# A change to a kernel

A Trainium2 kernel in raw Bass. Each change is traced through the code before it is run; then its result is given, and at the end why.

## The inputs

From the reference program:

~~~python
D_MODEL = 1024
BATCH = 1
SEQ = 1024
DEPTH = 2
DEC_BATCH = 8
DEC_SEQ = 1
PAST_LEN = 4096
PAGE_SIZE = 128
N_META = 16
N_A_LAYERS = DEPTH // 2
N_B_LAYERS = DEPTH - N_A_LAYERS
POOL_WINDOWS = (2, 4, 8, 16)
N_POOL_GROUPS = len(POOL_WINDOWS)
POOL_GROUP = D_MODEL // N_POOL_GROUPS
POOL_HIST = max(POOL_WINDOWS) - 1
N_HEADS = 8
QK_NOPE = 128
QK_ROPE = 64
V_HEAD = 128
Q_LORA = 384
KV_LORA = 256
ROPE_THETA = 10000.0
D_FF = -(-8 * D_MODEL // (3 * 256)) * 256
ALPHA = (2 * DEPTH) ** 0.25
BETA = (8 * DEPTH) ** -0.25
Q_BLOCK = 128
LN_EPS = 1e-5
RMS_EPS = 1e-6
SM_SCALE = (QK_NOPE + QK_ROPE) ** -0.5
kernel_name = "yoco_pool_mla_decoder_step"
_drawn_inputs = setup_inputs
def setup_inputs(seed: int = 0) -> dict:
    key = jax.random.key(seed)
    ks = jax.random.split(key, 24)
    n_pages = PAST_LEN // PAGE_SIZE
    n_used = DEC_BATCH * n_pages
    n_pool_pages = n_used + n_used // 4
    def nrm(k, shape, scale):
        return jax.random.normal(k, shape, jnp.float32) * scale
    page_table = jax.random.permutation(ks[5], n_pool_pages)[:n_used].reshape(DEC_BATCH, n_pages).astype(jnp.int32)
    return {
        'x_prompt': nrm(ks[0], (BATCH, SEQ, D_MODEL), 1.0),
        'x_sample': nrm(ks[1], (DEC_BATCH, DEC_SEQ, D_MODEL), 1.0),
        'state_pool': nrm(ks[2], (N_A_LAYERS, DEC_BATCH, POOL_HIST, D_MODEL), 1.0),
        'cache_ckv': nrm(ks[3], (n_pool_pages, PAGE_SIZE, KV_LORA), 1.0),
        'cache_kpe': nrm(ks[4], (n_pool_pages, PAGE_SIZE, QK_ROPE), 1.0),
        'page_table': page_table,
        'meta_tokens': nrm(ks[6], (N_META, D_MODEL), 1.0),
        'ln_g': 1.0 + nrm(ks[7], (DEPTH, 2, D_MODEL), 0.01),
        'ln_b': nrm(ks[8], (DEPTH, 2, D_MODEL), 0.01),
        'pool_w': nrm(ks[9], (N_A_LAYERS, N_POOL_GROUPS, POOL_GROUP, POOL_GROUP), POOL_GROUP ** -0.5 * BETA),
        'pool_scale': 1.0 + nrm(ks[10], (N_A_LAYERS, D_MODEL), 0.1),
        'w_gate': nrm(ks[11], (DEPTH, D_MODEL, D_FF), D_MODEL ** -0.5),
        'w_up': nrm(ks[12], (DEPTH, D_MODEL, D_FF), D_MODEL ** -0.5),
        'w_down': nrm(ks[13], (DEPTH, D_FF, D_MODEL), D_FF ** -0.5 * BETA),
        'wq_a': nrm(ks[14], (N_B_LAYERS, D_MODEL, Q_LORA), D_MODEL ** -0.5),
        'q_norm': 1.0 + nrm(ks[15], (N_B_LAYERS, Q_LORA), 0.01),
        'wq_b': nrm(ks[16], (N_B_LAYERS, Q_LORA, N_HEADS * (QK_NOPE + QK_ROPE)), Q_LORA ** -0.5),
        'wo': nrm(ks[17], (N_B_LAYERS, N_HEADS * V_HEAD, D_MODEL), (N_HEADS * V_HEAD) ** -0.5 * BETA),
        'wkv_a': nrm(ks[18], (D_MODEL, KV_LORA + QK_ROPE), D_MODEL ** -0.5),
        'kv_norm': 1.0 + nrm(ks[19], (KV_LORA,), 0.01),
        'wkv_b': nrm(ks[20], (KV_LORA, N_HEADS, QK_NOPE + V_HEAD), KV_LORA ** -0.5),
    }
def setup_inputs(seed=0):
    import zlib
    import numpy as np
    out = dict(_drawn_inputs(seed))
    spreads = {}
    factors = {'cache_ckv': 5.899,
     'cache_kpe': 8.0,
     'ln_g': 2.744,
     'ln_b': 2.685,
     'q_norm': 8.0,
     'kv_norm': 5.781}
    for name, (base, spread) in spreads.items():
        noise = np.random.default_rng([zlib.crc32(name.encode()), seed]).standard_normal(out[name].shape)
        drawn = base * np.exp(spread * noise) if base else spread * noise
        out[name] = __import__('jax').numpy.asarray(drawn.astype(out[name].dtype))
    for name, factor in factors.items():
        out[name] = (out[name] * factor).astype(out[name].dtype)
    return out
~~~

## The kernel

This version passes the check below. Parts that the changes do not touch are left out, as marked.

~~~python
from contextlib import ExitStack
import numpy as np
import concourse.bass as bass
from concourse import mybir
from concourse.alu_op_type import AluOpType as ALU
F32 = mybir.dt.float32
F32R = mybir.dt.float32r
I32 = mybir.dt.int32
ACT = mybir.ActivationFunctionType
AX = mybir.AxisListType
P = 128
BANK = 512
# ... lines 13 to 99 left out
class Sems:
    STAGES = ("mix", "ffn0", "att", "ffn1")
    def __init__(self, ctx, nc, tiles, steps):
# ... lines 103 to 105 left out
        every.update({n: 2 * tiles + 1 for n in ("turned", "turned_hi", "turned_lo")})
        every.update(gain_in=32, norm_steps=7 * rows + 2, unit_done=2 * rows, unit_taken=2 * rows)
# ... lines 108 to 117 left out
        before = self.STAGES[:self.STAGES.index(stage)]
# ... lines 119 to 941 left out
        else:
            runs.append([place, slot, 1])
    return runs
FILLS_BEFORE = [sum(len(fills_of(m % 8)) for m in range(n)) for n in range(65)]
RUNS_BEFORE = [0]
for _n in range(64):
    for _f in fills_of(_n % 8):
        RUNS_BEFORE.append(RUNS_BEFORE[-1] + len(runs_of(_f)))
def heads_sp(sp, k):
    s = k.s
    wq = k.wq_b[0].rearrange("(c p) e -> p c e", p=P)
    wkv = k.wkv_b.rearrange("(c p) h e -> p c h e", p=P)
    def load_own(h):
        sem = s["lat_raw_in%d" % (h % 2)]
        sp.dma_start(k.wn_raw(h), wq[:, :, k.head_q * h:k.head_q * h + P]).then_inc(sem, 16)
        sp.dma_start(k.wk_raw(h), wkv[:, :, h, 0:P]).then_inc(sem, 16)
    def load_rotary(j):
        for h in range(2):
            first = k.head_q * (2 * j + h) + P
            sp.dma_start(k.wr_raw(j)[:, :, h * k.rope:(h + 1) * k.rope], wq[:, :, first:first + k.rope])\
              .then_inc(s["lat_raw_in%d" % (2 + j % 2)], 16)
    def load_values(j):
        for c in range(2):
            sp.dma_start(k.wv_raw[:, c].rearrange("p (h e) -> p h e", h=2), wkv[:, c, 2 * j:2 * j + 2, P:2 * P])\
              .then_inc(s["wv_in"], 16)
    sp.wait_ge(s["lat_w_lo"], 8)
    load_rotary(0)
    load_own(0)
    load_values(0)
    load_own(1)
    load_rotary(1)
    sp.wait_ge(s["lat_ready"], latent_tasks(k))
    sp.dma_start(k.rope_cols[:, :, :], k.in_rope_cols.rearrange("p (c n) -> p c n", c=2)).then_inc(s["cols_in"], 16)
    for j in range(k.heads // 2):
        if 2 * j + 2 < k.heads:
            sp.wait_ge(s["wv_lo"], j + 1)
            load_values(j + 1)
            sp.wait_ge(s["sq_done"], 2 * j + 1)
            sp.wait_ge(s["own_w_lo"], 2 * (2 * j + 2))
            load_own(2 * j + 2)
            load_own(2 * j + 3)
            if 2 * j + 4 < k.heads:
                sp.wait_ge(s["wr_lo"], j + 1)
                load_rotary(j + 2)
    sp.wait_ge(s["own_w_lo"], 2 * k.heads)
    sp.wait_ge(s["sq_done"], k.heads)
    sp.wait_ge(s["sq_taken"], 6 * (k.heads // 2))
def split_own(eng, k, h, act):
    s = k.s
    for n, (raw, parts) in enumerate(((k.wn_raw(h), k.wn), (k.wk_raw(h), k.wk))):
        if act:
            if n == 0:
                eng.wait_ge(*s.at("lat_raw_in%d" % (h % 2), 32 + 32 * (h // 2 + 1)))
                if h:
                    last = max(v for u, v in k.unit_no.items() if u[0] in ("qn", "kn") and u[1] == h - 1)
                    eng.wait_ge(s["hd_unit_done"], last + 1)
            hi_part(eng, parts[:, 0], raw).then_inc(s["own_w_hi"], 1)
        else:
            eng.wait_ge(s["own_w_hi"], 2 * h + n + 1)
            lo_part(eng, parts[:, 1], raw, parts[:, 0]).then_inc(s["own_w_lo"], 1)
def split_rotary(eng, k, j, act):
    s = k.s
    if act:
        eng.wait_ge(s["lat_raw_in%d" % (2 + j % 2)], 32 + 32 * (j // 2 + 1))
        if j:
            eng.wait_ge(s["hd_unit_done"], k.unit_no["qp", j - 1, 1] + 1)
        hi_part(eng, k.wr[:, 0], k.wr_raw(j)).then_inc(s["wr_hi"], 1)
    else:
        eng.wait_ge(s["wr_hi"], j + 1)
        lo_part(eng, k.wr[:, 1], k.wr_raw(j), k.wr[:, 0]).then_inc(s["wr_lo"], 1)
def split_values(eng, k, j, act):
    s = k.s
    if act:
        eng.wait_ge(s["wv_in"], 32 * (j + 1))
        if j:
            eng.wait_ge(s["hd_unit_done"], k.unit_no["v", j - 1, 4] + 1)
        hi_part(eng, k.wv[:, 0], k.wv_raw).then_inc(s["wv_hi"], 1)
    else:
        eng.wait_ge(s["wv_hi"], j + 1)
        lo_part(eng, k.wv[:, 1], k.wv_raw, k.wv[:, 0]).then_inc(s["wv_lo"], 1)
# ... lines 1022 to 1028 stand in the diff
def unit_out(k, kind, h, t, bank):
    if kind == "qn":
        cols = slice(t * BANK, (t + 1) * BANK)
        return k.ps[:, bank, :], k.qn[:, h % 2, 0, cols], k.qn[:, h % 2, 1, cols]
    w = k.keys // 3
    cols = slice(t * w, (t + 1) * w)
    return k.ps[:, bank, 0:w], k.kn[:, h % 2, 0, cols], k.kn[:, h % 2, 1, cols]
def values_parts(k, j, t, bank):
    out = k.ps[:, bank, :].rearrange("p (b h e) -> p b h e", b=2, h=2)
    for h in range(2):
        v = k.v[:, :, values_slot(2 * j + h)]
        if t == 4:
            yield out[0:k.nm, 0, h, :], v[0:k.nm, 0, 0, :], v[0:k.nm, 1, 0, :]
        else:
            yield out[:, :, h, :], v[:, 0, 2 * t + 1:2 * t + 3, :], v[:, 1, 2 * t + 1:2 * t + 3, :]
def value_ops_before(k, j, t):
    return j * 10 + 2 * t
def heads_pe(pe, k):
    s = k.s
    pe.wait_ge(s["lat_lo"], latent_tasks(k))
    pe.wait_ge(s["extra_zero"], 8)
    def unit(kind, h, t, bank):
        out = k.ps[:, bank, :]
        if kind in ("qp", "qn"):
            if kind == "qp":
                pe.wait_ge(s["wr_lo"], h + 1)
            else:
                pe.wait_ge(s["own_w_lo"], 2 * h + 1)
            cols = slice(k.nm + t * BANK, k.nm + (t + 1) * BANK)
            w = k.wr if kind == "qp" else k.wn
            for c in range(3):
                mm = product(pe, out, [w[:, p, c, :] for p in range(2)], (k.lat[:, 0, 3 + c, cols], k.lat[:, 1, 3 + c, cols]),
                             c == 0, c == 2)
        elif kind == "kn":
            pe.wait_ge(s["own_w_lo"], 2 * h + 2)
            w0 = k.keys // 3
            cols = slice(t * w0, (t + 1) * w0)
            for c in range(2):
                mm = product(pe, out[:, 0:w0], [k.wk[:, p, c, :] for p in range(2)],
                             (k.lat[:, 0, c, cols], k.lat[:, 1, c, cols]), c == 0, c == 1)
        else:
            pe.wait_ge(s["wv_lo"], h + 1)
            for n, b in enumerate((2 * t + 1, 2 * t + 2) if t < 4 else (0,)):
                cols = slice(0, P) if b == 0 else slice(k.nm + (b - 1) * P, k.nm + b * P)
                for c in range(2):
                    mm = product(pe, out[:, 256 * n:256 * n + 256],
                                 (k.lat[:, 0, c, cols], k.lat[:, 1, c, cols]), [k.wv[:, p, c, :] for p in range(2)],
                                 c == 0, c == 1)
        mm.then_inc(s["hd_unit_done"], 1)
    def bank_left_by(h, kind, owner, t):
        pe.wait_ge(s["hd_unit_lo"], k.unit_no[kind, owner, t] + 1)
    def placed_units(h, n, place):
        for u in units_at(k, h, n, place):
            kind, owner, t, bank = u
            if h % 2 == 0:
                if (kind, t) == ("qp", 1):
                    bank_left_by(h, "v", h // 2, 4)
                elif (kind, t) == ("qn", 0):
                    bank_left_by(h, "kn", owner, 0)
                elif (kind, t) == ("qn", 1):
                    bank_left_by(h, *(("qp", h // 2 + 1, 1) if h + 2 < k.heads else ("v", h // 2, 4)))
                elif (kind, t) == ("kn", 1):
                    bank_left_by(h, "qn", owner, 0)
                elif (kind, t) == ("kn", 2):
                    bank_left_by(h, "kn", owner, 1)
            else:
                pair = (h + 1) // 2
                if (kind, t) == ("kn", 1):
                    bank_left_by(h, "kn", owner, 0)
                elif (kind, t) == ("kn", 2):
                    bank_left_by(h, "qn", owner, 1)
                elif (kind, t) == ("v", 0):
                    bank_left_by(h, "kn", h + 1, 1)
                elif (kind, t) == ("v", 1):
                    bank_left_by(h, "kn", h + 1, 2)
                elif (kind, t) == ("v", 2):
                    bank_left_by(h, "v", pair, 1)
                elif (kind, t) == ("v", 3):
                    bank_left_by(h, "v", pair, 2)
            unit(*u)
# ... lines 1109 to 1122 left out
    def sample_latent_queries(j):
        pe.wait_ge(s["sq_taken"], 6 * j + 1)
        pe.wait_ge(s["sq_copied"], 5 * j + 5)
        pe.wait_ge(s["o_copied"], 8 * j + 2)
        for h in range(2):
            for c in range(2):
                m = 2 * h + c
                mm = pe.matmul(k.ps[:, 7, 256 + 8 * m:264 + 8 * m], k.key_w[:, m, :], k.sq_nope[:, h, :], start=True, stop=True)
        mm.then_inc(s["sq_done"], 1)
    def scores(h, i):
# ... lines 1133 to 1135 left out
        if i == 0:
            pe.wait_ge(s["hd_unit_lo"], max(k.unit_no["qn", h, 0], k.unit_no["kn", h, 0]) + 1)
            pe.wait_ge(s["qp_lo"], 2 * h + 2)
# ... lines 1139 to 1212 left out
    for m in range(8 * k.heads + 3):
# ... lines 1214 to 1228 left out
        if h < k.heads and h % 2 == 0 and n == 7:
            sample_latent_queries(h // 2)
    pe.wait_ge(s["o_copied"], 4 * k.heads)
def heads_act(act, k):
# ... lines 1233 to 1236 left out
        if kind == "qp":
            if h:
                act.wait_ge(s["qp_steps"], 4 * (h - 1) + 2 * t + 2)
            for a in range(4):
                b = a ^ 1
                act.activation(k.swapped[t][32 * a:32 * a + 32, :], k.ps[32 * b:32 * b + 32, bank, :], ACT.Copy)\
                   .then_inc(s["swapped"], 1)
            return
        if kind == "v":
            for src, hi, _ in values_parts(k, h, t, bank):
                hi_part(act, hi, src).then_inc(s["v_hi"], 1)
            return
        src, hi, _ = unit_out(k, kind, h, t, bank)
        hi_part(act, hi, src, k.sm_scale if kind == "qn" else 1.0).then_inc(s["hd_unit_hi"], 1)
    def rotary_query(h):
        half = h % 2
        if h >= 2:
            act.wait_ge(s["s_done"], 8 * (h - 1))
        for t in range(2):
            cols = slice(t * BANK, (t + 1) * BANK)
            rows = slice(64 * half, 64 * half + 64)
            act.wait_ge(s["qp_steps"], 4 * (h // 2) + 2 * t + 2)
            hi_part(act, k.qp[rows, half, cols], k.rotated[rows, t, :]).then_inc(s["qp_hi"], 1)
    def sample_queries(j):
        act.wait_ge(s["sq_done"], 2 * j + 1)
        for a in range(4):
            b = a ^ 1
            act.activation(k.sq_swapped[32 * a:32 * a + 32, :], k.ps[32 * b:32 * b + 32, 7, 272:280], ACT.Copy)\
               .then_inc(s["sq_copied"], 1)
        act.activation(k.key_w.rearrange("p m n -> p (m n)"), k.ps[:, 2, :], ACT.Copy).then_inc(s["sq_copied"], 1)
    def exp(m):
        i = m % 8
        pieces, w = score_pieces(k, i)
        act.wait_ge(s["max_done"], m + 1)
        if m >= 2:
            act.wait_ge(s["filled"], FILLS_BEFORE[m - 1])
        act.activation(k.probs[:, m % 2, 0:pieces * w].rearrange("p (c w) -> p c w", c=pieces),
                       k.ps[:, SCORE_BANKS[i % 2]:SCORE_BANKS[i % 2] + pieces, 0:w], ACT.Exp,
                       bias=k.neg_max[:, m % 2:m % 2 + 1], scale=1.0,
                       accum_out=k.row_sum[:, m % 2:m % 2 + 1]).then_inc(s["exp_done"], 1)
    def turned(m, f):
        fills = fills_of(m % 8)
        if f >= len(fills):
            return
        if f == 0 and m % 2 == 0 and m:
            act.wait_ge(s["pv_done"], m // 2)
        g = FILLS_BEFORE[m] + f
        act.wait_ge(s["filled"], g + 1)
        for place, slot, count in runs_of(fills[f]):
            src, hi, _ = turned_view(k, g, m, place, slot, count)
            hi_part(act, hi, src).then_inc(s["pt_hi"], 1)
    def out(g):
        h, gp = g // 4, g % 4
        act.wait_ge(s["pv_done"], g + 1)
        act.activation(k.ot[:, h, gp * 256:(gp + 1) * 256], k.ps[:, 7, 0:256], ACT.Copy).then_inc(s["o_copied"], 1)
    act.wait_ge(s["spilled"], 16)
    act.wait_ge(s["lat_lo"], latent_tasks(k))
    act.wait_ge(s["extra_zero"], 8)
    split_rotary(act, k, 0, True)
    split_own(act, k, 0, True)
    split_values(act, k, 0, True)
    for u in PROLOGUE:
        unit(u)
        if u[:3] == ("kn", 0, 0):
            rotary_query(0)
    split_rotary(act, k, 1, True)
    split_own(act, k, 1, True)
    for m in range(8 * k.heads + 3):
        h, n = m // 8, m % 8
        turns = 2 <= m < 8 * k.heads + 2
        for u in units_at(k, h, n, EARLY):
            unit(u)
        if n % 2 == 0 and m >= 4:
            out((m - 4) // 2)
        if turns:
            turned(m - 2, 0)
            turned(m - 2, 1)
        if h < k.heads:
            exp(m)
        for u in units_at(k, h, n, MID):
# ... lines 1317 to 1323 stand in the diff
        if h < k.heads:
            if n == 5 and h % 2 == 0:
                sample_queries(h // 2)
            split_times(act, k, h, n, True)
def turned_view(k, g, m, place, slot, count):
    cols = slice((m % 2) * P, (m % 2 + 1) * P)
    src = k.ps[:, 5 + g % 2, place * P:(place + count) * P].rearrange("p (b n) -> p b n", b=count)
    return src, k.pt[:, 0, slot:slot + count, cols], k.pt[:, 1, slot:slot + count, cols]
def heads_dve(dve, k):
    s = k.s
    def unit(u):
        kind, h, t, bank = u
        number = k.unit_no[u[:3]]
        if kind == "qp":
            cols = slice(t * BANK, (t + 1) * BANK)
# ... lines 1339 to 1344 stand in the diff
            dve.wait_ge(s["hd_unit_lo"], number + 1)
            dve.wait_ge(s["qp_steps"], 4 * h + 2 * t + 1)
            dve.tensor_tensor(rotated, rotated, k.swapped[t], ALU.add).then_inc(s["qp_steps"], 1)
            return
        if kind == "v":
            before = value_ops_before(k, h, t)
            parts = list(values_parts(k, h, t, bank))
            dve.wait_ge(s["v_hi"], before + len(parts))
            for n, (src, hi, lo) in enumerate(parts):
                lo_part(dve, lo, src, hi).then_inc(s["v_lo"], 1)
            dve.wait_ge(s["v_lo"], before + len(parts))
            dve.sem_inc(s["hd_unit_lo"], 1)
            return
        src, hi, lo = unit_out(k, kind, h, t, bank)
        dve.wait_ge(s["hd_unit_hi"], operands_before(number))
        lo_part(dve, lo, src, hi, k.sm_scale if kind == "qn" else None).then_inc(s["hd_unit_lo"], 1)
    def operands_before(number):
        return sum(v <= number for u, v in k.unit_no.items() if u[0] in ("qn", "kn"))
    def rotary_query(h):
        half = h % 2
        rows, others = slice(64 * half, 64 * half + 64), slice(64 - 64 * half, 128 - 64 * half)
        for t in range(2):
            cols = slice(t * BANK, (t + 1) * BANK)
            dve.wait_ge(s["qp_hi"], 2 * h + t + 1)
            lo_part(dve, k.qp[others, half, cols], k.rotated[rows, t, :], k.qp[rows, half, cols]).then_inc(s["qp_lo"], 1)
    def sample_queries(j):
        dve.wait_ge(s["sq_copied"], 5 * j + 4)
        src = k.ps[:, 7, 256:272].rearrange("p (h b) -> p h b", h=2)
        dve.tensor_scalar(k.sq_nope, src, k.sm_scale, None, ALU.mult).then_inc(s["sq_taken"], 1)
        o = KEPT.at["rope_sample"][0]
        cos, sin = k.kept[:, o:o + 1], k.kept[:, o + 1:o + 2]
        dve.tensor_scalar(k.sq_swapped, k.sq_swapped, sin, k.sm_scale, ALU.mult, ALU.mult).then_inc(s["sq_steps"], 1)
        dve.tensor_scalar(k.sq_rotated, k.ps[:, 7, 272:280], cos, k.sm_scale, ALU.mult, ALU.mult).then_inc(s["sq_steps"], 1)
        dve.wait_ge(s["sq_steps"], 3 * j + 2)
        dve.tensor_tensor(k.sq_rotated, k.sq_rotated, k.sq_swapped, ALU.add).then_inc(s["sq_steps"], 1)
        dve.wait_ge(s["sq_steps"], 3 * j + 3)
        for h in range(2):
            for half in range(2):
                dve.tensor_copy(k.sq_pe_of(j, h, half), k.sq_rotated[64 * h:64 * h + 64, :]).then_inc(s["sq_taken"], 1)
    def sample_latent_queries(j):
        dve.wait_ge(s["sq_done"], 2 * j + 2)
        dve.tensor_copy(k.sq_lat_of(j), k.ps[:, 7, 256:288].rearrange("p (h m b) -> p h m b", h=2, m=2)).then_inc(s["sq_taken"], 1)
    def row_max(m):
        i = m % 8
        pieces, w = score_pieces(k, i)
        b0 = SCORE_BANKS[i % 2]
        dve.wait_ge(s["s_done"], m + 1)
        masked = pieces * w - (k.nm + P * i)
        o = KEPT.at["mask"][0]
        last = k.ps[:, b0 + pieces - 1, w - masked:w]
        dve.tensor_tensor(last, last, k.kept[:, o:o + masked], ALU.add).then_inc(s["masked"], 1)
        dve.wait_ge(s["masked"], m + 1)
        dve.tensor_reduce(k.neg_max[:, m % 2:m % 2 + 1], k.ps[:, b0:b0 + pieces, 0:w], AX.XY, ALU.max, negate=True)\
           .then_inc(s["max_done"], 1)
    def normalise(m):
        pieces, w = score_pieces(k, m % 8)
        dve.wait_ge(s["exp_done"], m + 1)
        dve.reciprocal(k.row_inv[:, m % 2:m % 2 + 1], k.row_sum[:, m % 2:m % 2 + 1]).then_inc(s["inv"], 1)
        dve.wait_ge(s["inv"], m + 1)
        p = k.probs[:, m % 2, 0:pieces * w]
        dve.tensor_scalar(p, p, k.row_inv[:, m % 2:m % 2 + 1], None, ALU.mult).then_inc(s["p_ready"], 1)
    def turned(m, f):
        fills = fills_of(m % 8)
        if f >= len(fills):
            return
        g = FILLS_BEFORE[m] + f
        dve.wait_ge(s["pt_hi"], RUNS_BEFORE[g + 1])
        for place, slot, count in runs_of(fills[f]):
            src, hi, lo = turned_view(k, g, m, place, slot, count)
            lo_part(dve, lo, src, hi).then_inc(s["pt_lo"], 1)
    dve.wait_ge(s["cols_in"], 16)
    dve.wait_ge(s["extra_zero"], 8)
    for u in PROLOGUE:
        unit(u)
        if u[:3] == ("kn", 0, 0):
            rotary_query(0)
    for m in range(8 * k.heads + 2):
        h, n = m // 8, m % 8
        turns = m >= 2
        if h < k.heads and h % 2 == 0 and n == 6:
            sample_queries(h // 2)
# ... lines 1426 to 1436 stand in the diff
            normalise(m)
        for u in units_at(k, h, n, MID):
# ... lines 1439 to 1448 stand in the diff
        pool.memset(k.pt[:, part, EXTRA_SLOT, 0:P].bitcast(F32), 0.0).then_inc(k.s["extra_zero"], 1)
        for slot in range(3):
            pool.memset(k.v[:, part, slot, 0, :].bitcast(F32), 0.0).then_inc(k.s["extra_zero"], 1)
    split_rotary(pool, k, 0, False)
    split_own(pool, k, 0, False)
    split_values(pool, k, 0, False)
    split_rotary(pool, k, 1, False)
    split_own(pool, k, 1, False)
    for h in range(k.heads):
        for n in range(8):
            split_times(pool, k, h, n, False)
CHUNKS = 8
BAND, BAND_HI, BAND_LO = 184, 56, 120
KEY_BANKS = (0, 1, 2, 7)
SCORE_BANK, VALUE_BANK, SMALL_BANK, PROB_BANK, TAIL_BANK = 3, 4, 5, 6, 7
def page_index_dve(dve, k):
    o = KEPT.at["row_in_block"][0]
    dve.wait_ge(k.s["pages_in"], 16)
    dve.wait_ge(k.s["kept_in"], 16)
    for q in range(4):
        rows = slice(32 * q, 32 * q + 32)
        dve.tensor_scalar(k.block[rows, :], k.pages[rows, q::4], float(32), k.kept[rows, o:o + 1], ALU.mult, ALU.add)\
           .then_inc(k.s["block_ready"], 1)
def decode_steps(eng, step):
    for c in range(CHUNKS):
        step(0, 0, c, True, c >= 1, False)
    for c in range(CHUNKS):
        step(1, 1, c, True, True, c >= 2)
    with eng.Fori(1, 4) as j:
        for par in range(2):
            for c in range(CHUNKS):
                step(2 * j + par, par, c, True, True, True)
    for c in range(CHUNKS):
        step(8, 0, c, False, c == 0, True)
    for c in range(4):
        step(9, 1, c, False, False, c < 2)
def softmax_of(b):
    return not isinstance(b, int) or 1 <= b <= 8
def split_outputs(k, eng, b, c, act):
    if not isinstance(b, int) or b < 8:
        return
    h = c - 2 if b == 8 else c + 6
    if not 0 <= h < k.heads:
        return
    if act:
        if h == 0:
            eng.wait_ge(k.s["dpv_done"], 7 * CHUNKS)
        hi_part(eng, k.xt_hi[:, h, 0:k.seq], k.ot[:, h, :]).then_inc(k.s["o_hi"], 1)
    else:
        eng.wait_ge(k.s["o_hi"], h + 1)
        if h == k.heads - 1:
            eng.wait_ge(k.s["dpv_done"], 7 * CHUNKS + 1)
        lo_part(eng, k.xt_lo[:, h, 0:k.seq], k.ot[:, h, :], k.xt_hi[:, h, 0:k.seq]).then_inc(k.s["o_lo"], 1)
def output_of(b):
    return not isinstance(b, int) or 2 <= b <= 9
def decode_sp(sp, k):
    s = k.s
    for slot in range(3):
        sp.wait_ge(s["lat_out%d" % slot], 16 * lat_outs(k, slot))
    sp.wait_ge(s["hd_unit_done"], len(k.unit_no))
    sp.wait_ge(s["s_done"], 8 * k.heads)
    sp.wait_ge(s["qp_steps"], 2 * k.heads)
    sp.dma_start(k.ckv_new, k.ckv_sample[0]).then_inc(s["new_in"], 16)
    with sp.Fori(1, 8) as b:
        sp.wait_ge(s["late_taken"], 2 * b)
        sp.dma_start(k.ckv_new, k.ckv_sample[bass.ds(b, 1), 0, :]).then_inc(s["new_in"], 16)
    sp.wait_ge(s["dc_lo"], k.ns * CHUNKS)
    for r in range(2):
        sp.dma_start(k.value_w[:, r], k.wkv_b[r * P:(r + 1) * P, :, P:2 * P]).then_inc(s["value_w_in"], 16)
def decode_pool(pool, k):
    s = k.s
    ckv = k.cache_ckv.rearrange("g (r i) e -> (g r) (i e)", i=4)
    kpe = k.cache_kpe.rearrange("g (r i) e -> (g r) (i e)", i=4)
    pool.wait_ge(s["own_w_lo"], 2 * k.heads)
    pool.wait_ge(s["qp_lo"], 2 * k.heads)
    pool.wait_ge(s["sq_done"], k.heads)
    pool.wait_ge(s["sq_taken"], 6 * (k.heads // 2))
    pool.wait_ge(s["filled"], FILLS_BEFORE[8 * k.heads])
    pool.wait_ge(s["pv_done"], 4 * k.heads)
    pool.wait_ge(s["s_done"], 8 * k.heads)
# ... lines 1529 to 1875 left out
    k.rank, k.rope, k.heads = k.kv_norm.shape[0], k.cache_kpe.shape[2], k.wkv_b.shape[1]
# ... lines 1877 to 1888 left out
        plain = sb("plain", [P, 18224], F32)
# ... lines 1890 to 1896 left out
        k.split, k.plain, k.cut = split, plain, cut
# ... lines 1898 to 2073 left out
    heads = a["wkv_b"].shape[1]
# ... lines 2075 to 2100 left out
~~~

## The check

Each version is built for the chip and then run in the instruction-level simulator with its race detector on. The run must end, and the outputs must be finite and agree with the reference within bounds. A version can fail by a data race, a semaphore race, a deadlock, NaN or inf, wrong values, a read of memory that it has not written, or a refusal by the build. The simulator fills memory that was never written with NaN and refuses most reads of bytes that still belong to an earlier tile.

## Change 1, to the kernel above

~~~diff
--- before.py
+++ after.py
@@ -1022,7 +1022,7 @@
 def split_times(eng, k, h, n, act):
     if n == 5 and h % 2 and h + 3 < k.heads:
         split_rotary(eng, k, h // 2 + 2, act)
-    if n == 7 and h + 2 < k.heads:
+    if n == 6 and h + 2 < k.heads:
         split_own(eng, k, h + 2, act)
         if h % 2 == 0:
             split_values(eng, k, h // 2 + 1, act)
@@ -1317,7 +1317,7 @@
             unit(u)
         if turns:
             turned(m - 2, 2)
-        if h + 1 < k.heads and n == 0:
+        if h + 1 < k.heads and n == 1:
             rotary_query(h + 1)
         for u in units_at(k, h, n, LATE):
             unit(u)
@@ -1339,6 +1339,7 @@
             dve.wait_ge(s["swapped"], 8 * h + 4 * t + 4)
             if h:
                 dve.wait_ge(s["qp_hi"], 4 * h)
+                dve.wait_ge(s["qp_lo"], 4 * h)
             rotated = k.rotated[:, t, :]
             dve.tensor_tensor(rotated, k.ps[:, bank, :], k.rope_cols[:, 0, cols], ALU.mult).then_inc(s["hd_unit_lo"], 1)
             dve.tensor_tensor(k.swapped[t], k.swapped[t], k.rope_cols[:, 1, cols], ALU.mult).then_inc(s["qp_steps"], 1)
@@ -1426,11 +1427,16 @@
         if m:
             for u in units_at(k, (m - 1) // 8, (m - 1) % 8, LATE):
                 unit(u)
+        if n == 7:
+            turned(m - 2, 0)
+            turned(m - 2, 1)
+            if h % 2 == 0:
+                sample_latent_queries(h // 2)
         if h < k.heads:
             row_max(m)
         for u in units_at(k, h, n, EARLY):
             unit(u)
-        if turns:
+        if turns and n != 7:
             turned(m - 2, 0)
             turned(m - 2, 1)
         if h < k.heads:
@@ -1439,10 +1445,8 @@
             unit(u)
         if turns:
             turned(m - 2, 2)
-        if h + 1 < k.heads and n == 0:
+        if h + 1 < k.heads and n == 1:
             rotary_query(h + 1)
-        if h < k.heads and h % 2 == 0 and n == 7:
-            sample_latent_queries(h // 2)
 def heads_pool(pool, k):
     pool.wait_ge(k.s["lat_unit_done"], latent_tasks(k))
     for part in range(2):
~~~

### Trace

1. The diff, hunk by hunk.
 - `split_times`: the own-weight and value splits move from n==7 to n==6. Both ACT and Pool call it. Touches `wn`, `wk`, `wv`, `own_w_hi/lo`, `wv_hi/lo`.
 - `heads_act`: `rotary_query(h + 1)` moves from n==0 to n==1. Touches `qp`, `rotated`, `qp_hi`.
 - DVE "qp" unit: adds `wait_ge(s["qp_lo"], 4 * h)`.
 - `heads_dve`, n==7: `turned(m-2, 0)`, `turned(m-2, 1)` and, for even h, `sample_latent_queries` go before `row_max(m)`. Touches banks 5, 6, 7, `pt_lo`, `sq_taken`.
 - The old `turned` call gains `n != 7`.
 - DVE `rotary_query(h + 1)` moves to n==1, and the old `sample_latent_queries` call at the end of n==7 goes.

2. Are the moved splits consistent between ACT and Pool? Both call `split_times(..., h, n, ...)` and take the change together. For odd h the order is rotary at n=5, then own at n=6. For even h it is own, then values, at n=6. Pool waits `own_w_hi` at 2h+n+1 and `wv_hi` at j+1, and these counts do not depend on n. The two queues still agree.

3. Does the raw weight arrive for n==6? Take h=0: ACT `split_own(2)` waits `lat_raw_in0` >= 32+32*2 = 96. SP issues `load_own(2)` after `wv_lo` >= 1 (prologue), `sq_done` >= 1 and `own_w_lo` >= 4 (`split_own(0)` and `split_own(1)`, before the loop). `sq_done` 1 is already needed by ACT's `sample_queries(0)` at n==5, one iteration before. No ACT instruction after n==6 stands in SP's way. Middle, h=2: `wv_lo` >= 2 comes from `split_values(1)` at h=0, `own_w_lo` >= 8 from `split_own(3)` at h=1, `sq_done` >= 3 at h=2 before n==5 ends on ACT. Last, h=5: `split_own(7)` uses a load issued with that for 6. Supply holds, with a longer stall at worst.

4. Does the earlier split overwrite weights PE still reads? ACT waits `hd_unit_done` >= last+1, over the qn and kn units of head h+1. `split_values` waits for `("v", j-1, 4)`. These are completion increments on the matmuls, so the overwrite is ordered.

5. Can that wait close a cycle at n==6? ACT stops at the end of m=8h+6 until PE finishes the last qn/kn unit of head h+1. If that unit stood in PE's iteration 8h+7 behind a wait that needs ACT's work of iteration 8h+7, this would hang. For odd h the printed chain puts v0 and v1 after kn1 and kn2 of h+1, then v2 and v3 after v1 and v2, so kn2 is not the end of the head. For even h the chains are kn0→qn0→kn1→kn2 and v4→qp1→qn1. `units_at` is left out, so whether the last falls at n=7 is not visible. This stays open, with no cycle on the printed lines.

6. Rotary at n==1, ACT side. With h'=h+1, the wait `s_done` >= 8(h'-1) = 8h means heads up to h-1 are scored; head h' shares its half with head h'-2 = h-1, so the overwritten `qp` half is free. `qp_steps` >= 4(h'//2)+2t+2 belongs to pair h'//2. For h=0, h'=1: 2 and 4, met in the prologue. For h=1, h'=2: 6 and 8, pair 1, whose units stand in even head 0 (`("qp", h // 2 + 1, 1)`). Scores of h' wait `qp_lo` >= 2h'+2, needed only from head h' onward, seven iterations later. Closed.

7. The new wait `qp_lo` >= 4h. `lo_part` in `rotary_query` increments `qp_lo` twice per head, so two heads give 4 and pairs before h give 4h. The count is exact, and the wait orders the DVE reads of `rotated` before the write of `rotated`. The Trainium skill warns that consecutive Vector instructions are not made safe by the drain, so this wait is meaningful.

8. Can DVE wait on itself? For pair p the unit needs rotary of head 2p-1, issued at h=2p-2, n==1, after the MID units. The pair p units are in that same even head. If qp p,0 were at n=0 LATE (DVE runs it at the start of n=1), or at n=1 EARLY or MID, DVE would block ahead of its own `lo_part`. The existing `qp_hi` >= 4h wait imposed the same order, one iteration earlier: units after n==0 MID. The placement table is left out. On the printed chain, qp1 follows v4 of pair h//2 through DVE's `hd_unit_lo`, which places it behind another unit; qp0's place is not shown. Open, but the new wait at the right threshold suggests no printed contradiction.

9. DVE at n==7: is `turned` early legal? m is at least 7, so m-2 is at least 5. The largest m with n==7 is 8·heads-1, so h is in range. `turned(m-2, f)` waits `pt_hi` from ACT, and ACT issues `turned(m-2, 0)` and `(m-2, 1)` before `exp(m)`. They therefore need no `max_done` of m. With `n != 7` on the old call, each fill is still split once and `pt_lo` still rises in order. Fill 2 follows after MID as before.

10. `sample_latent_queries(j)` before `row_max(m)`, m=8h+7, h=2j. DVE waits `sq_done` >= 2j+2, from PE at the end of its iteration n==7. PE's printed waits there: `sq_taken` >= 6j+1 is DVE's n==6 work; `sq_copied` >= 5j+5 is ACT's n==5 work; `o_copied` >= 8j+2 is `out(8j+1)`, ACT at (m-4)/2 = 8j+1, so m = 16j+6, before its `exp`. For j=0: 1, 5, 2, with `out(1)` at m=6. None needs `row_max(8h+7)`.

11. What else does PE need in iteration 8h+7? A third fill, if row m-2 had one, would reuse the bank of fill 0 (5+g%2), so it would need `pt_lo` of fill 0, which DVE now issues before blocking. `normalise(m-1)` has passed. The pair product for rows m-4 and m-3 pairs with ACT's even-m `out`, so odd m=8h+7 appears free of it. Placed units at n=7 wait for units DVE handles; LATE ones of n=6 are run before the block. A dependence on a placed unit of the same iteration would close a cycle, and PE lines 1214–1228 are left out.

12. Memory of the moved read. It reads bank 7, columns 256:288, after the matmul's own increment, and earlier than before relative to DVE's later work. `sq_taken` counts stay in order: five from n==6 (1+4), then the sixth. PE lines for the next bank 7 writes are left out, but an earlier read narrows any window. Operands and engines are unchanged, so the build rules are untouched.

13. Weighing. No count is wrong; no printed order is broken; no new name is read. The riskiest new access is DVE's blocking wait on `sq_done` ahead of `row_max(m)`, closed by PE's waits `sq_taken` 6j+1, `sq_copied` 5j+5 and `o_copied` 8j+2, all met by work of n<=6. The remaining danger is a hang through the unseen unit table (steps 5, 8, 11). The forecast is a pass, with deadlock the main alternative.

Verdict before the run: it passes the check (chance of passing: 68 in 100).

### Result

The version passed the check. It also gave the right result on a Trainium2 chip.

## Why change 1 passed

A near version failed with a data race:

~~~text
RaceCondition: Single-core race (core 0)
WRITE(plain) without proper synchronization with prior op READ(plain) which is DVE instruction #918, but this WRITE is only synchronized with DVE instructions through #915.
Prior Instruction I-15039 : DVE TensorTensor wait:S[qp_hi]>=3 out=[dt.float32r@split_set+3584:[[37952, 64], [1, 512]]] in=[dt.float32@plain_set+1183140:[[18224, 64], [1, 512]], dt.float32@split_set+2432512:[[37952, 64], [1, 512]]] op=AluOpType.subtract  update:S[qp_lo]++1
[cut]
~~~

From that version to this one:

~~~diff
--- before.py
+++ after.py
@@ -1023,5 +1023,5 @@
     if n == 5 and h % 2 and h + 3 < k.heads:
         split_rotary(eng, k, h // 2 + 2, act)
-    if n == 7 and h + 2 < k.heads:
+    if n == 6 and h + 2 < k.heads:
         split_own(eng, k, h + 2, act)
         if h % 2 == 0:
@@ -1340,4 +1340,5 @@
             if h:
                 dve.wait_ge(s["qp_hi"], 4 * h)
+                dve.wait_ge(s["qp_lo"], 4 * h)
             rotated = k.rotated[:, t, :]
             dve.tensor_tensor(rotated, k.ps[:, bank, :], k.rope_cols[:, 0, cols], ALU.mult).then_inc(s["hd_unit_lo"], 1)
@@ -1430,8 +1431,8 @@
             turned(m - 2, 0)
             turned(m - 2, 1)
+            if h % 2 == 0:
+                sample_latent_queries(h // 2)
         if h < k.heads:
             row_max(m)
-        if n == 7 and h % 2 == 0:
-            sample_latent_queries(h // 2)
         for u in units_at(k, h, n, EARLY):
             unit(u)
~~~

The riskiest move puts DVE's `rotary_query(h + 1)` at n==1. Its `lo_part` reads `k.rotated`, and the next pair's "qp" unit overwrites that tile on the same queue.

The near version already had that move but not `dve.wait_ge(s["qp_lo"], 4 * h)`. Its message names the read: DVE #918 with `qp_hi>=3`, which is 2h+t+1 for head 1, t=0, reading partitions 64 to 127 of `plain`. A later WRITE was ordered with DVE only through #915. The cut hides the writer; likely it is `dve.tensor_tensor(rotated, k.ps[:, bank, :], ...)` of pair 1. The old wait, `qp_hi` >= 4, counts ACT's increments, which come before the DVE reads and say nothing of their end.

`qp_lo` rises only when those reads complete, twice per head. 4h therefore covers both heads of every earlier pair. The other two hunks of the repair touch neither `rotated` nor `qp_hi` nor `qp_lo`. If the writer is that DVE instruction, the message shows that the checker wants a completion wait even within DVE's queue.

In the kernel before the change, likely the move's absence protected this: with the reads at n==0, `row_max(1)` waits on `masked`, a later DVE increment, before the write. At n==1 the reads follow that wait, and LATE units come before the next `row_max`. `units_at` is left out, so the place is not certain.

The trace in hindsight. The forecast was right. Step 7 decided it: two `qp_lo` increments per head, 4 per pair, so 4h is exact and orders the reads before the overwrite.

One reason there is false: "consecutive Vector instructions are not made safe by the drain". The Trainium skill's Vector engine page measures this for a same-engine read-after-write; this hazard is write-after-read, and the message is what demands the wait.

Steps 5, 8 and 11 rested on the left-out placement table and PE lines; the pass settles their hang doubts for this build. Step 13 ranked the `sq_done` wait as riskiest, while the near run shows the `rotated` overwrite failing first. Whether the near version's `sample_latent_queries` after `row_max(m)` would hang is not run, since the race came first. Step 8 is false where it says that the existing `qp_hi` >= 4h wait "imposed the same order": `qp_hi` counts ACT's `hi_part`, so that wait never held the write behind DVE's own `lo_part`, and the near version had it and still raced. The other recounted numbers hold.

To carry over. When an operation that reads a reused buffer moves later on the Vector queue, check that the next overwrite waits, directly or through another engine that has waited, on the readers' own completion count or on a later DVE compute increment (or follows an explicit drain), since the count that fed those readers, raised before they ran, does not cover them in the checker.
